# A change to a kernel

A Trainium2 kernel in raw Bass. Each change is traced through the code before it is run; then its result is given, and at the end why.

## The inputs

From the reference program:

~~~python
D_MODEL = 1024
BATCH = 1
SEQ = 256
DEPTH = 2
N_BIAS_HEADS = 8
N_BUCKETS = 32
MAX_DISTANCE = 128
Q_BLOCK = 128
NEG = -1e30
EPS = 1e-6
N_HEADS_A = 8
HEAD_DIM_A = 64
MOBA_BLOCK = 256
MOBA_TOPK = 3
LRU_WIDTH = D_MODEL // 2
LRU_BLOCKS = 8
LRU_BLOCK = LRU_WIDTH // LRU_BLOCKS
CONV_WIDTH = 4
LRU_C = 8.0
N_HEADS_C = 8
HEAD_DIM_C = D_MODEL // N_HEADS_C
N_KV_GROUPS = 2
HEADS_PER_GROUP = N_HEADS_C // N_KV_GROUPS
CMP_LEN = 32
CMP_STRIDE = 16
CMP_HIDDEN = 256
SEL_BLOCK = 64
SEL_TOPK = 16
WINDOW = 512
SEL_FORCE = 1e4
D_FF = 4 * D_MODEL
N_EVEN = (DEPTH + 1) // 2
N_ODD = DEPTH // 2
AB_IN = 3 * N_HEADS_A * HEAD_DIM_A + 2 * LRU_WIDTH
AB_OUT = N_HEADS_A * HEAD_DIM_A + LRU_WIDTH
C_KV = N_KV_GROUPS * HEAD_DIM_C
C_IN = N_HEADS_C * HEAD_DIM_C + 6 * C_KV + 3 * N_HEADS_C
C_OUT = N_HEADS_C * HEAD_DIM_C
kernel_name = 'hybrid_moba_rglru_nsa_trunk'
~~~

The reference program's inputs, by name, type and shape:

~~~text
x: float32 [1, 256, 1024]
rel_bias: float32 [32, 8]
ab_w_in: float32 [1, 1024, 2560]
ab_conv_w: float32 [1, 4, 512]
ab_conv_b: float32 [1, 512]
ab_w_rg: float32 [1, 8, 64, 64]
ab_b_rg: float32 [1, 512]
ab_w_ig: float32 [1, 8, 64, 64]
ab_b_ig: float32 [1, 512]
ab_lru_lambda: float32 [1, 512]
ab_w_out: float32 [1, 1024, 1024]
c_w_in: float32 [1, 1024, 2584]
c_cmp_pos_k: float32 [1, 32, 128]
c_cmp_pos_v: float32 [1, 32, 128]
c_cmp_k_w1: float32 [1, 4096, 256]
c_cmp_k_w2: float32 [1, 256, 128]
c_cmp_v_w1: float32 [1, 4096, 256]
c_cmp_v_w2: float32 [1, 256, 128]
c_w_out: float32 [1, 1024, 1024]
norm_mix_pre: float32 [2, 1024]
norm_mix_post: float32 [2, 1024]
norm_mlp_pre: float32 [2, 1024]
norm_mlp_post: float32 [2, 1024]
w_up: float32 [2, 1024, 4096]
w_down: float32 [2, 4096, 1024]
~~~

## The kernel

This version passes the check below. Parts that the changes do not touch are left out, as marked.

~~~python
import math
from contextlib import ExitStack
import numpy as np
import concourse.bass as bass
from concourse import mybir
F32 = mybir.dt.float32
F32R = mybir.dt.float32r
ALU = mybir.AluOpType
ACT = mybir.ActivationFunctionType
AX = mybir.AxisListType
P = 128
T = 256
TT = T // P
# ... lines 14 to 16 left out
HEADS = 8
# ... lines 18 to 22 left out
W = 512
CT = W // P
TAPS = 4
LRU_C = 8.0
DH_A = 64
DH_C = 128
GROUPS = 2
PER_GROUP = HEADS // GROUPS
CMP_LEN = 32
CMP_STRIDE = 16
NC = (T - CMP_LEN) // CMP_STRIDE + 1
CMP_HIDDEN = 256
NPAD = 32
BUCKETS = 32
# ... lines 37 to 41 left out
QS = (QS_A, QS_B, QS_C, QS_D)
# ... lines 43 to 49 left out
JOBS = 3 * HEADS
# ... lines 51 to 61 left out
def cmp_keys(i):
    return ((i + 1) * P - CMP_LEN) // CMP_STRIDE + 1
# ... lines 64 to 70 left out
KCMP_STEP, VCMP_STEP = (1 + next(s for s, units in FILL1.items() if (c, 1) in units) for c in (CMPK + 3, CMPV + 3))
def trunk(nc, x_in, w_stream, gains, lru_vec, lru_gate, rel_bias, bias_select, ident_in, gate_w,
          cmp_pos, cmp_w2, out):
    with ExitStack() as ctx:
        def sb(name, shape, dt=F32):
            return ctx.enter_context(nc.sbuf_tensor(name, shape, dt))
        def sem(name):
            return ctx.enter_context(nc.semaphore(name))
        raw = sb("raw", [P, RING, CHUNK])
        w_hi = sb("w_hi", [P, RING, CHUNK], F32R)
        w_lo = sb("w_lo", [P, RING, CHUNK], F32R)
        x = sb("x", [P, TT, D])
        tok = sb("tok", [P, TT, D])
        t_hi = sb("t_hi", [P, KT, T], F32R)
        t_lo = sb("t_lo", [P, KT, T], F32R)
        gain = sb("gain", [P, 2, D])
        toep = sb("toep", [P, HEADS, 3 * P])
        qT = sb("qT", [P, HEADS, T])
        kT = sb("kT", [P, 4, T])
        v = sb("v", [P, TT, W])
        xr = sb("xr", [P, CT, T + TAPS - 1])
        xc = tok[:, :, W:]
        decay = qT[:, CT:, :]
        def xc_tile(t):
            return xc[:, t // 2, (t % 2) * T:(t % 2 + 1) * T]
        def pairs(buf):
            return buf[:, :, :].rearrange("p (a b) t -> p a (b t)", a=2)
        rg = sb("rg", [P, CT, T])
        ig = sb("ig", [P, CT, T])
        lgate = ig[:, :, :].rearrange("p a t -> p (a t)").rearrange("p (w t n) -> p w t n", w=2, t=CT)
        mixb = sb("mixb", [P, CT, T])
        relu, square = rg[:, 0:2, :], rg[:, 2:4, :]
        cmp_in = rg
# ... lines 104 to 113 stand in the diff
        junk = sneg[:, :, :].rearrange("p a n -> p (a n)").bitcast(mybir.dt.bfloat16)[:, 0:D]
# ... lines 115 to 120 stand in the diff
        coef = sb("coef", [P, 2 * JOBS])
        stat = sb("stat", [P, 2, 4, 4 * TT])
        lvec = sb("lvec", [P, CT, 8])
        sp = sb("sp", [P, 6, CT])
        ident = sb("ident", [P, P])
        one_root = sb("one_root", [P, 1])
        table = sb("table", [BUCKETS + 1, HEADS])
        select = decay[0:BUCKETS + 1, 0:2, :].rearrange("p a t -> p (a t)")[:, 0:3 * P - 1]
        ext = mixb[0:HEADS, 0:2, :].rearrange("p a t -> p (a t)")[:, 0:3 * P - 1]
        xr_flat, ig_flat = (b[:, :, :].rearrange("p a t -> p (a t)") for b in (xr, ig))
        w2 = xr_flat[:, 2 * CMP_HIDDEN:2 * CMP_HIDDEN + 4 * P].rearrange("p (w t n) -> p w t n", w=2, t=2)
        gw = ig_flat[:, 0:KT * 3 * HEADS].rearrange("p (k n) -> p k n", k=KT)
        pos = ig_flat[:, CMP_LEN * GROUPS * NC:CMP_LEN * (GROUPS * NC + 2)].rearrange("p (w l) -> p w l", w=2)
        gw_hi = sb("gw_hi", [P, KT, 3 * HEADS], F32R)
        gw_lo = sb("gw_lo", [P, KT, 3 * HEADS], F32R)
        gates = sb("gates", [P, TT, 3 * HEADS])
        hkT = sb("hkT", [P, 2, GROUPS * NC])
        kcmp = lvec[:, :, :].rearrange("p t v -> p (t v)")[:, 0:GROUPS * NC]
        vcmp = ig_flat.rearrange("p (g n) -> p g n", g=GROUPS)
        cst = sb("cst", [P, TT, 4, HEADS])
        acc = ctx.enter_context(nc.psum_tensor("acc", [P, 4, 512], F32))
        wk = [ctx.enter_context(nc.psum_tensor(f"wk{i}", [P, 512], F32)) for i in range(4)]
        ext_dram = nc.dram_tensor("bias_rows", [HEADS, P, 3 * P - 1], F32, kind="Internal").ap()
        landed = [sem(f"landed{i}") for i in range(RING)]
        hi_ready, lo_ready = sem("hi_ready"), sem("lo_ready")
        half_done = sem("half_done")
        x_landed = [sem("x_landed0"), sem("x_landed1")]
        gain_landed = [sem("gain_post_landed"), sem("gain_pre_landed")]
        lru_landed, nsa_landed, small_landed, table_landed = (sem("lru_landed"), sem("nsa_landed"), sem("ident_landed"),
                                                              sem("table_landed"))
        ext_stored, toep_landed, out_stored = sem("ext_stored"), sem("toep_landed"), sem("out_stored")
        cleared, table_one, zeros = sem("cleared"), sem("table_one"), sem("zeros")
        ext_done, ext_read = sem("ext_done"), sem("ext_read")
        unit_done, unit_read = sem("unit_done"), sem("unit_read")
        post_sq, post_mul, post_std, x_ready = sem("post_sq"), sem("post_mul"), sem("post_std"), sem("x_ready")
        pre_std, xn_ready = sem("pre_std"), sem("xn_ready")
        xT_done, tT_hi, tT_ready = sem("xT_done"), sem("tT_hi"), sem("tT_ready")
        relu_ready, squared, h_ready = sem("relu_ready"), sem("squared"), sem("h_ready")
        sp_ready, xc_ready = sem("sp_ready"), sem("xc_ready")
        lru_gates_done, lru_gates = sem("lru_gates_done"), sem("lru_gates")
        decays, beta2_ready, beta_ready, ob_ready = sem("decays"), sem("beta2_ready"), sem("beta_ready"), sem("ob_ready")
        lru_b = sem("lru_b")
# ... lines 163 to 169 stand in the diff
        oc_ready = sem("oc_ready")
        oT_done, oT_hi, oT_ready = sem("oT_done"), sem("oT_hi"), sem("oT_ready")
        gelu_ready = sem("gelu_ready")
        act_step, dve_step = sem("act_step"), sem("dve_step")
        def unit_bank(c, half):
            return acc[:, half, :] if c - 1 in OPENS.values() else wk[half]
        def job(k):
# ... lines 177 to 179 left out
            g = head // PER_GROUP
            return head, DH_C, 0, head, GROUPS * branch + g, (GROUPS * branch + g) * DH_C
        block = ctx.enter_context(nc.Block())
        @block.sync
        def _(eng):
# ... lines 185 to 189 left out
            eng.dma_start(ident[:, :], ident_in).then_inc(small_landed, 16)
# ... lines 191 to 194 left out
            with eng.Fori(0, CHUNKS // RING - 1) as j:
                for c in range(RING):
                    eng.wait_ge(lo_ready, j * RING + (c + 1))
                    eng.dma_start(raw[:, c, :], w_stream[bass.ds(j * RING + (RING + c), 1)]
                                  .rearrange("o p f -> (o p) f")).then_inc(landed[c], 16)
            for i in range(TT):
                for half in range(2):
                    cols = slice(half * 512, (half + 1) * 512)
# ... lines 203 to 206 left out
        def _(eng):
            def load_gain(which, row):
                eng.dma_start(gain[:, which, :], bass.AP(gains.tensor, row * D, [[0, P], [1, D]]))\
                   .then_inc(gain_landed[which], 16)
# ... lines 211 to 215 left out
            eng.dma_start(lvec[:, :, :], lru_vec).then_inc(lru_landed, 16)
            eng.dma_start(lgate, lru_gate).then_inc(lru_landed, 16)
            eng.memset(xr[:, :, 0:TAPS - 1], 0.0).then_inc(cleared, 1)
            eng.wait_ge(ext_read, 1)
            eng.dma_start(ext_dram, bass.AP(ext.tensor, ext.offset, [list(ext.ap[0]), [0, P], list(ext.ap[1])]))\
               .then_inc(ext_stored, 16)
            eng.wait_ge(ext_stored, 16)
            rows = 3 * P - 1
# ... lines 224 to 238 left out
        def _(eng):
            def hi(c, load, used):
# ... lines 241 to 243 left out
                nc.scalar.activation(w_hi[:, c, :], raw[:, c, :], ACT.Copy).then_inc(hi_ready, 1)
# ... lines 245 to 248 left out
            def link(ins):
                steps[0] += 1
                ins.then_inc(act_step, 1)
                eng.wait_ge(act_step, steps[0])
            def post(b, i):
# ... lines 254 to 262 left out
                nc.scalar.activation(std, second, ACT.Sqrt, scale=1.0 / D, bias=share).then_inc(post_std, 1)
            def pre(b, i):
# ... lines 265 to 276 left out
                nc.scalar.activation(std, second, ACT.Sqrt, scale=1.0 / D, bias=share).then_inc(pre_std, 1)
            def turned(b, i):
                for half in range(2):
                    eng.wait_ge(xT_done, 2 * (TT * b + i) + half + 1)
                    nc.scalar.activation(t_hi[:, 4 * half:4 * half + 4, i * P:(i + 1) * P],
                                         wk[2 + half][:, :].rearrange("p (k t) -> p k t", k=4),
                                         ACT.Copy).then_inc(tT_hi, 1)
# ... lines 284 to 290 left out
            def evacuate(c, half):
                u = unit_of(c, half)
                src = unit_bank(c, half)[:, 0:T]
                func, scale = ACT.Copy, 1.0
# ... lines 295 to 300 left out
                elif c in (QA, QB):
                    dst, scale = qT[:, c - QA + half, :], -DH_A ** -0.5
# ... lines 303 to 306 left out
                elif c in QS:
                    dst, scale = qT[:, 2 * QS.index(c) + half, :], -DH_C ** -0.5
# ... lines 309 to 315 left out
                nc.scalar.activation(dst, src, func, scale=scale).then_inc(unit_read, 1)
            def exps(k):
                eng.wait_ge(sneg_ready, k + 1)
                if k >= 2:
                    eng.wait_ge(pT_done, k - 1)
                for i, (a, n) in enumerate(((0, P), (P, 2 * P))):
                    e = nc.scalar.activation(prob[:, k % 2, a:a + n], sneg[:, k % 2, a:a + n], ACT.Exp,
                                             scale=-1.0, bias=mneg[:, 2 * k + i:2 * k + i + 1],
                                             accum_out=sums[:, 2 * k + i:2 * k + i + 1])
                e.then_inc(exp_done, 1)
            def mlp(first, unit0):
                def relus(c, u, j4=0):
                    for s in range(2):
# ... lines 329 to 331 left out
                        nc.scalar.activation(relu[:, s, :], wk[s][:, 0:T], ACT.Relu).then_inc(unit_read, 1)
# ... lines 333 to 344 left out
            def o_parts(before, groups):
                for n, (i, half, bank) in enumerate(groups, before):
                    eng.wait_ge(oT_done, n + 1)
                    nc.scalar.activation(t_hi[:, 4 * half:4 * half + 4, i * P:(i + 1) * P],
                                         wk[bank][:, :].rearrange("p (k t) -> p k t", k=4),
                                         ACT.Copy).then_inc(oT_hi, 1)
# ... lines 351 to 360 left out
            for c in range(V0, QB):
                split(c + LEAD)
                if c == V0 + 1:
                    eng.wait_ge(sp_ready, 1)
                    nc.scalar.activation(sp[:, 1, :], sp[:, 0, :], ACT.Exp).then_inc(sp_ready, 1)
                for half in range(2):
                    evacuate(c, half)
            def lru(s):
                if s == 0:
                    eng.wait_ge(lru_gates_done, 1)
                    for w in range(2):
# ... lines 372 to 391 stand in the diff
            for k in range(JOBS0):
                for c, half in FILL0.get(k, []):
                    if half == 0:
                        split(c + LEAD)
# ... lines 396 to 400 left out
            for a in range(2):
                gated = xr[:, 2 * a:2 * a + 2, 0:T]
                nc.scalar.activation(gated, gated, ACT.Gelu_apprx_tanh).then_inc(gelu_ready, 1)
# ... lines 404 to 411 left out
                split(c + LEAD)
                for half in range(2):
                    evacuate(c, half)
            for i in range(TT):
# ... lines 416 to 422 stand in the diff
                exps(k)
                for c, half in FILL1.get(k, []):
                    if c < CMPK:
                        evacuate(c, half)
# ... lines 427 to 440 stand in the diff
                split(c + LEAD)
            boundary(3)
            mlp(MLP1, UNIT_MLP1)
            for i in range(TT):
                post(4, i)
        @block.vector
        def _(eng):
            steps = [0]
            def link(ins):
                steps[0] += 1
                ins.then_inc(dve_step, 1)
                eng.wait_ge(dve_step, steps[0])
# ... lines 453 to 459 left out
            def post(b, i):
# ... lines 461 to 465 left out
                nc.vector.tensor_tensor(tok[:, i, 512:], acc[:, 2 * i + 1, :], gain[:, 0, 512:], ALU.mult)\
                  .then_inc(post_mul, 1)
                eng.wait_ge(post_sq, k + 1)
                link(nc.vector.tensor_tensor(tok[:, i, 0:512], acc[:, 2 * i, :], gain[:, 0, 0:512], ALU.mult))
                eng.wait_ge(post_std, k + 1)
                link(nc.vector.reciprocal(std, std))
                for half in range(2):
                    cols = slice(half * 512, (half + 1) * 512)
                    nc.vector.scalar_tensor_tensor(out=x[:, i, cols], in0=tok[:, i, cols], scalar=std,
                                                   in1=x[:, i, cols], op0=ALU.mult, op1=ALU.add).then_inc(x_ready, 1)
            def pre(b, i):
# ... lines 477 to 487 left out
                nc.vector.tensor_scalar(diag[:, i, :], ident[:, :], std, None, ALU.mult).then_inc(xn_ready, 1)
            def turned(b, i):
                for half in range(2):
                    eng.wait_ge(tT_hi, 2 * (TT * b + i) + half + 1)
                    dst = slice(4 * half, 4 * half + 4), slice(i * P, (i + 1) * P)
                    nc.vector.tensor_tensor(t_lo[:, dst[0], dst[1]],
                                            wk[2 + half][:, :].rearrange("p (k t) -> p k t", k=4),
# ... lines 495 to 503 left out
            def scores(k):
# ... lines 505 to 508 left out
                for i, (a, n) in enumerate(((0, P), (P, 2 * P))):
                    s = nc.vector.tensor_tensor_reduce(
                        out=sneg[:, k % 2, a:a + n], in0=wk[2 + k % 2][:, a:a + n],
                        in1=toep[:, head, a:a + n], scale=1.0, scalar=3.0e38, op0=ALU.add, op1=ALU.min,
                        accum_out=mneg[:, 2 * k + i:2 * k + i + 1])
                s.then_inc(sneg_ready, 1)
# ... lines 515 to 519 left out
            def head_out(k):
# ... lines 521 to 525 left out
                if k >= JOBS0:
                    branch = 1 + (k - JOBS0) // HEADS
                    eng.wait_ge(gates_ready, TT)
                    link(nc.vector.tensor_tensor(c2, c2, gates[:, :, 3 * head + branch], ALU.mult))
                eng.wait_ge(pv_done, k + 1)
                for i in range(TT):
                    dst = tok[:, i, head * d:(head + 1) * d]
                    src = acc[:, 2 + k % 2, i * T:i * T + d]
                    if k < 2 * HEADS:
                        o = nc.vector.tensor_scalar(dst, src, coef[:, 2 * k + i:2 * k + i + 1], None, ALU.mult)
# ... lines 536 to 543 stand in the diff
            def pipeline(first, last, fill, extra):
                for s in range(first, last + 2):
                    if s < last:
                        scores(s)
                    if first <= s - 1 < last:
# ... lines 549 to 555 left out
            def squares(slot, s, read, sq):
# ... lines 557 to 559 left out
                nc.vector.tensor_tensor(h_hi[:, slot, :], relu[:, s, :], relu[:, s, :], ALU.mult)
                nc.vector.tensor_tensor(square[:, s, :], relu[:, s, :], relu[:, s, :], ALU.mult)\
                  .then_inc(squared, 1)
                eng.wait_ge(squared, sq + 1)
                nc.vector.tensor_tensor(h_lo[:, slot, :], square[:, s, :], h_hi[:, slot, :].bitcast(F32),
# ... lines 565 to 583 left out
            def o_parts(before, groups):
                for n, (i, half, bank) in enumerate(groups, before):
                    eng.wait_ge(oT_hi, n + 1)
                    dst = slice(4 * half, 4 * half + 4), slice(i * P, (i + 1) * P)
                    nc.vector.tensor_tensor(t_lo[:, dst[0], dst[1]],
                                            wk[bank][:, :].rearrange("p (k t) -> p k t", k=4),
# ... lines 590 to 599 left out
            for c in range(V0, QB):
                split(c + LEAD)
                if c == V0:
                    lam = lvec[:, :, 7]
                    eng.wait_ge(lru_landed, 32)
                    nc.vector.scalar_tensor_tensor(out=sp[:, 0, :], in0=lam, scalar=-1.0, in1=lam, op0=ALU.mult,
                                                   op1=ALU.min).then_inc(sp_ready, 1)
# ... lines 607 to 609 left out
                if c == XR:
                    eng.wait_ge(sp_ready, 2)
                    link(nc.vector.tensor_scalar(sp[:, 2, :], sp[:, 1, :], 2.0, None, ALU.add))
                    link(nc.vector.reciprocal(sp[:, 2, :], sp[:, 2, :]))
                    link(nc.vector.tensor_tensor(sp[:, 1, :], sp[:, 1, :], sp[:, 2, :], ALU.mult))
                    link(nc.vector.tensor_tensor(sp[:, 2, :], sp[:, 1, :], sp[:, 1, :], ALU.mult))
                    link(nc.vector.memset(sp[:, 3, :], 1.0 / 17))
                    for odd in range(15, 0, -2):
                        link(nc.vector.tensor_tensor(sp[:, 3, :], sp[:, 3, :], sp[:, 2, :], ALU.mult))
                        link(nc.vector.tensor_scalar(sp[:, 3, :], sp[:, 3, :], 1.0 / odd, None, ALU.add))
                    link(nc.vector.tensor_tensor(sp[:, 3, :], sp[:, 3, :], sp[:, 1, :], ALU.mult))
                    link(nc.vector.tensor_scalar(sp[:, 3, :], sp[:, 3, :], 2.0 * LRU_C, None, ALU.mult))
                    link(nc.vector.tensor_scalar(sp[:, 2, :], lam, -LRU_C, 0.0, ALU.mult, ALU.max))
                    link(nc.vector.tensor_tensor(sp[:, 3, :], sp[:, 3, :], sp[:, 2, :], ALU.add))
                    nc.vector.tensor_scalar(sp[:, 4, :], sp[:, 3, :], -1.0, None, ALU.mult)
# ... lines 625 to 656 stand in the diff
                tiles, feats = slice(2 * a, 2 * a + 2), slice(CT + 2 * a, CT + 2 * a + 2)
                eng.wait_ge(gelu_ready, a + 1)
                link(nc.vector.tensor_tensor(rg[:, tiles, :], xc[:, a, :].rearrange("p (b t) -> p b t", b=2),
                                             xr[:, tiles, 0:T], ALU.mult))
                link(nc.vector.tensor_copy(t_hi[:, feats, :], rg[:, tiles, :]))
                nc.vector.tensor_tensor(t_lo[:, feats, :], rg[:, tiles, :], t_hi[:, feats, :].bitcast(F32),
# ... lines 663 to 669 left out
            eng.wait_ge(nsa_landed, 48)
            link(nc.vector.tensor_copy(gw_hi[:, :, :], gw))
            nc.vector.tensor_tensor(gw_lo[:, :, :], gw, gw_hi[:, :, :].bitcast(F32), ALU.subtract)\
              .then_inc(gw_ready, 1)
            for c in range(Q1, QS_B):
# ... lines 675 to 681 stand in the diff
                    eng.wait_ge(flat_ready, 1)
                for g in range(GROUPS):
                    s = src[:, g, :]
# ... lines 685 to 717 stand in the diff
                if i == 0:
                    eng.wait_ge(cs_done, 1)
                link(nc.vector.tensor_tensor(s_i, cmp_scored[:, i, :, 0:n], cmp_bias[i], ALU.add))
                link(nc.vector.tensor_reduce(cst[:, i, 0, :], s_i, AX.X, ALU.min))
                m = cst[:, i, 0, :]
                nc.vector.tensor_tensor(s_i, s_i, bass.AP(m.tensor, m.offset, [list(m.ap[0]), [1, HEADS], [0, n]]),
                                        ALU.subtract).then_inc(cs_ready, 1)
            def cmp_probs(i):
                e_i = ce[:, i, :, 0:cmp_keys(i)]
                eng.wait_ge(ce_exp, i + 1)
                nc.vector.scalar_tensor_tensor(out=e_i, in0=cmp_bias[i], scalar=MASKED / 10, in1=e_i,
                                               op0=ALU.is_lt, op1=ALU.mult).then_inc(ce_ready, 1)
                eng.wait_ge(ce_ready, i + 1)
                link(nc.vector.tensor_reduce(cst[:, i, 1, :], e_i, AX.X, ALU.add))
                link(nc.vector.tensor_scalar(cst[:, i, 1, :], cst[:, i, 1, :], 1e-30, None, ALU.max))
                link(nc.vector.reciprocal(cst[:, i, 2, :], cst[:, i, 1, :]))
# ... lines 734 to 740 stand in the diff
                    o = nc.vector.scalar_tensor_tensor(out=dst, in0=wk[2 * i + g][:, j * P:(j + 1) * P],
                                                       scalar=cst[:, i, 3, h:h + 1], in1=dst,
                                                       op0=ALU.mult, op1=ALU.add)
                o.then_inc(oc_ready, 1)
            cmp_scored = wk[0][:, 0:T].rearrange("p (i h n) -> p i h n", i=TT, h=HEADS)
            cmp_bias = [toep[:, :, CMP_LEN - 1:P:CMP_STRIDE], toep[:, :, P + CMP_LEN - 1::CMP_STRIDE]]
            flattened = next(s for s, units in FILL1.items() if (VC, 1) in units)
            def extra(s):
                units = FILL1.get(s, [])
                for which in range(2):
# ... lines 751 to 778 stand in the diff
            boundary(3)
            mlp(MLP1, UNIT_MLP1)
            for i in range(TT):
                post(4, i)
        @block.tensor
        def _(eng):
            PASSES = ((0, 0), (1, 0), (0, 1))
            t_part, w_part, h_part = (t_hi, t_lo), (w_hi, w_lo), (h_hi, h_lo)
            def group(psum, lhsT, rhs, n, before=lambda k: None):
                for k in range(n):
                    before(k)
                    for a, w in PASSES:
                        m = nc.tensor.matmul(psum, lhsT(k, a, w), rhs(k, a, w), start=k == 0 and (a, w) == (0, 0),
                                             stop=k == n - 1 and (a, w) == PASSES[-1])
# ... lines 793 to 795 left out
            def up_unit(slot, half, bank, before=lambda k: None):
                return group(wk[bank][:, 0:T],
# ... lines 798 to 809 left out
            def products(i, slot, r0, part, first=False, last=False):
                for half in range(2):
                    for r in range(2):
                        for a, w in PASSES:
                            m = nc.tensor.matmul(
# ... lines 815 to 818 left out
                                stop=last and r == 1 and (a, w) == PASSES[-1])
# ... lines 820 to 866 left out
            def transposed_o(groups, ready):
                for i, half, bank in groups:
                    ready(i)
                    for q in range(4):
                        k = 4 * half + q
                        m = nc.tensor.transpose(wk[bank][:, q * P:(q + 1) * P], tok[:, i, k * P:(k + 1) * P],
                                                ident[:, :])
                    m.then_inc(oT_done, 1)
            def scores(k):
                head, d, p0, qs, ks, v0 = job(k)
                eng.wait_ge(unit_read, unit_of(last_chunk(k), 1) + 1)
                if k >= 2:
                    eng.wait_ge(sneg_ready, k - 1)
                bank = wk[2 + k % 2]
                q, kk = qT[p0:p0 + d, qs, :], kT[p0:p0 + d, ks, :]
                nc.tensor.matmul(bank[:, 0:P], q[:, 0:P], kk[:, 0:P], start=True, stop=True)
                nc.tensor.matmul(bank[:, P:3 * P], q[:, P:T], kk, start=True, stop=True).then_inc(scores_done, 1)
            def turn(k):
# ... lines 885 to 887 left out
                for n in range(3):
                    m = nc.tensor.transpose(acc[:, k % 2, n * P:(n + 1) * P], prob[:, k % 2, n * P:(n + 1) * P],
                                            ident[:, :])
                m.then_inc(pT_done, 1)
            def values(k):
                head, d, p0, qs, ks, v0 = job(k)
                eng.wait_ge(pT_ready, k + 1)
                if k >= 2:
                    eng.wait_ge(o_ready, k - 1)
# ... lines 897 to 899 left out
                nc.tensor.matmul(bank[:, T:T + d], pt[:, P:2 * P], v[:, 0, v0:v0 + d], start=True, stop=False)
                nc.tensor.matmul(bank[:, T:T + d], pt[:, 2 * P:3 * P], v[:, 1, v0:v0 + d], start=False, stop=True)\
# ... lines 902 to 913 left out
            def cmp_unit(c, half):
                if c < CMPK:
                    return unit(c, half)
                which, at = divmod(c - CMPK, 4)
                if half == 0:
                    eng.wait_ge(lo_ready, c + 1)
                if at == 0 and half == 0:
                    eng.wait_ge(flat_ready, which + 1)
# ... lines 922 to 940 stand in the diff
                if which == 0:
                    for t in range(2):
                        m = nc.tensor.matmul(wk[0][:, P:P + GROUPS * NC], w2[:, 0, t, :], hkT[:, t, :],
                                             start=t == 0, stop=t == 1)
                else:
                    for g in range(GROUPS):
                        for t in range(2):
                            m = nc.tensor.matmul(wk[1][:, T + g * P:T + (g + 1) * P],
                                                 hvT[:, t, g, :, :].rearrange("p j n -> p (j n)"),
                                                 w2[:, 1, t, :], start=t == 0, stop=t == 1)
                m.then_inc(kv_done, 1)
# ... lines 952 to 974 left out
            eng.wait_ge(small_landed, 16)
            opening(0)
            eng.wait_ge(table_landed, 32)
            nc.tensor.matmul(acc[0:HEADS, 3, 0:3 * P - 1], table[:, :], select, start=True, stop=True)\
# ... lines 979 to 985 stand in the diff
                    m = nc.tensor.matmul(acc[:, t, w * T:(w + 1) * T], lgate[:, w, t, :], xc_tile(t),
                                         start=True, stop=True)
            m.then_inc(lru_gates_done, 1)
            def extra0(s):
                if s == 0:
                    eng.wait_ge(lru_gates, 8)
            pipeline(0, JOBS0, FILL0, unit, extra0)
            transposed_o(((0, 0, 2), (1, 0, 3)), lambda i: eng.wait_ge(o_ready, JOBS0))
            eng.wait_ge(ob_ready, 1)
            out_chunk(OUT0, CT, True)
            eng.wait_ge(ob_ready, 2)
            out_chunk(OUT0 + 1, CT + 2, False)
# ... lines 998 to 1000 left out
            keep_clock(12, ident[:, :])
# ... lines 1002 to 1007 left out
            for i in range(TT):
                group(wk[2 + i][:, 0:3 * HEADS], lambda k, a, w: t_part[a][:, k, i * P:(i + 1) * P],
                      lambda k, a, w: (gw_hi, gw_lo)[w][:, k, :], KT).then_inc(gates_done, 1)
            eng.wait_ge(gates_ready, TT)
            def extra(s):
                if s == KCMP_STEP:
                    hidden_turned(0)
                if s == KCMP_STEP + 1:
                    compressed(0)
                if s == KCMP_STEP + 2:
                    eng.wait_ge(kv_ready, 1)
                    for i in range(TT):
                        for h in range(HEADS):
                            g, at = h // PER_GROUP, (i * HEADS + h) * 16
# ... lines 1022 to 1031 stand in the diff
                            at = (i * GROUPS + g) * P
# ... lines 1033 to 1050 stand in the diff
            eng.wait_ge(oT_ready, 6)
            products(1, OUT1 % RING, 0, t_part, True).then_inc(half_done, 1)
            out_chunk(OUT1 + 1, 2, False)
            closing(OUT1 + 2, (4, 6), t_part)
            turned(3, 0)
            keep_clock(12, ident[:, :])
            turned(3, 1)
            mlp(3, MLP1, UNIT_MLP1)
def bucket_rows():
    exact = BUCKETS // 2
    rows = np.zeros((BUCKETS + 1, 3 * P - 1), np.float32)
    for j in range(3 * P - 1):
        n = T - 1 - j
        if n < 0:
            rows[BUCKETS, j] = MASKED
        elif n < exact:
            rows[n, j] = -1.0
        else:
            large = exact + int(math.log(n / exact) / math.log(128 / exact) * (BUCKETS - exact))
            rows[min(large, BUCKETS - 1), j] = -1.0
    return rows
# ... lines 1072 to 1074 left out
def rows(w):
    return w.reshape(-1, 2, P, D).transpose(0, 2, 1, 3).reshape(-1, P, 2 * D)
def places(w):
    return w.reshape(-1, 8, P, CMP_HIDDEN).transpose(0, 2, 1, 3).reshape(-1, P, CHUNK)
def kernel(**inputs):
# ... lines 1080 to 1085 left out
    def mlp_stream(layer):
        up, down = columns(a["w_up"][layer]), rows(a["w_down"][layer])
# ... lines 1088 to 1091 left out
    def q_part(j):
        return columns(c_in[:, j * GROUPS * DH_C:(j + 1) * GROUPS * DH_C])
# ... lines 1094 to 1129 left out
~~~

## The check

Each version is built for the chip and then run in the instruction-level simulator with its race detector on. The run must end, and the outputs must be finite and agree with the reference within bounds. A version can fail by a data race, a semaphore race, a deadlock, NaN or inf, wrong values, a read of memory that it has not written, or a refusal by the build. The simulator fills memory that was never written with NaN and refuses most reads of bytes that still belong to an earlier tile.

## Change 1, to the kernel above

~~~diff
--- before.py
+++ after.py
@@ -104,10 +104,9 @@
         hidden = xr[:, :, :].rearrange("p a t -> p (a t)")[:, 0:2 * CMP_HIDDEN].rearrange("p (w n) -> p w n", w=2)
         hvT = mixb[:, 0:2, :].rearrange("p t (g j n) -> p t g j n", g=GROUPS, j=PER_GROUP)
         ce = mixb[:, 2:4, :].rearrange("p i (h n) -> p i h n", h=HEADS)
-        flat_hi = sb("flat_hi", [P, 2, CMP_LEN * GROUPS * NC], F32R)
-        flat_lo = sb("flat_lo", [P, 2, CMP_LEN * GROUPS * NC], F32R)
-        h_hi, h_lo = (f[:, :, :].rearrange("p w n -> p (w n)")[:, 0:4 * T].rearrange("p (s t) -> p s t", s=4)
-                      for f in (flat_hi, flat_lo))
+        flat = sb("flat", [P, 2, CMP_LEN, 2, GROUPS * NC], F32R)
+        h_flat = flat[:, :, :, :, :].rearrange("p w l a n -> p (w l a n)")[:, 0:8 * T]
+        h_hi, h_lo = (h_flat[:, n * 4 * T:(n + 1) * 4 * T].rearrange("p (s t) -> p s t", s=4) for n in range(2))
         sneg = sb("sneg", [P, 2, 3 * P])
         prob = sb("prob", [P, 2, 3 * P])
         diag = prob[:, :, 0:P]
@@ -115,6 +114,7 @@
         pT = sb("pT", [P, 2, 3 * P])
         rg_flat = rg[:, :, :].rearrange("p a t -> p (a t)")
         cs = rg_flat[:, 0:T].rearrange("p (i h n) -> p i h n", i=TT, h=HEADS)
+        halves_sum = rg_flat[0:2 * GROUPS * NC, 3 * T:3 * T + GROUPS * NC]
         cpT = rg_flat[:, T:3 * T].rearrange("p (i g t) -> p i g t", i=TT, g=GROUPS)
         mneg = sb("mneg", [P, 2 * JOBS])
         sums = sb("sums", [P, 2 * JOBS])
@@ -163,7 +163,7 @@
         scores_done, sneg_ready, exp_done = sem("scores_done"), sem("sneg_ready"), sem("exp_done")
         pT_done, pT_ready, pv_done, o_ready = sem("pT_done"), sem("pT_ready"), sem("pv_done"), sem("o_ready")
         gw_ready, gates_done, gates_ready = sem("gw_ready"), sem("gates_done"), sem("gates_ready")
-        flat_ready, cmp_gelu = sem("flat_ready"), sem("cmp_gelu")
+        flat_ready, cmp_product = sem("flat_ready"), sem("cmp_product")
         hT_done, hT_ready, kv_done, kv_ready = sem("hT_done"), sem("hT_ready"), sem("kv_done"), sem("kv_ready")
         cs_done, cs_ready, ce_exp, ce_ready = sem("cs_done"), sem("cs_ready"), sem("ce_exp"), sem("ce_ready")
         cpT_done, cpT_ready, cpv_done = sem("cpT_done"), sem("cpT_ready"), sem("cpv_done")
@@ -372,20 +372,20 @@
                         for t in range(CT):
                             nc.scalar.activation((rg, ig)[w][:, t, :], acc[:, t, w * T:(w + 1) * T],
                                                  ACT.Sigmoid, bias=lvec[:, t, 5 + w:6 + w]).then_inc(lru_gates, 1)
-                if s == 1:
-                    eng.wait_ge(lru_gates, 8)
-                    eng.wait_ge(sp_ready, 3)
-                    eng.wait_ge(ext_stored, 16)
-                    for w in range(2):
-                        for t in range(CT):
-                            nc.scalar.activation((decay, mixb)[w][:, t, :], rg[:, t, :], ACT.Exp,
-                                                 scale=sp[:, 4 + w, t:t + 1]).then_inc(decays, 1)
-                if s == 2:
+                if s in (1, 2):
+                    if s == 1:
+                        eng.wait_ge(lru_gates, 8)
+                        eng.wait_ge(sp_ready, 3)
+                        eng.wait_ge(ext_stored, 16)
+                    for t in range(CT):
+                        nc.scalar.activation((decay, mixb)[s - 1][:, t, :], rg[:, t, :], ACT.Exp,
+                                             scale=sp[:, 3 + s, t:t + 1]).then_inc(decays, 1)
+                if s == 3:
                     eng.wait_ge(decays, 2 * CT)
                     for t in range(CT):
                         nc.scalar.activation(rg[:, t, :], rg[:, t, :], ACT.Tanh, scale=sp[:, 3, t:t + 1])\
                           .then_inc(decays, 1)
-                if s == 3:
+                if s == 4:
                     eng.wait_ge(beta2_ready, 1)
                     nc.scalar.activation(mixb[:, :, :], mixb[:, :, :], ACT.Sqrt).then_inc(beta_ready, 1)
             lru(0)
@@ -416,7 +416,24 @@
                 eng.wait_ge(gates_done, i + 1)
                 nc.scalar.activation(gates[:, i, :], wk[2 + i][:, 0:3 * HEADS], ACT.Sigmoid)\
                   .then_inc(gates_ready, 1)
+            def cmp_hidden(which):
+                eng.wait_ge(hT_done, which + 1)
+                for t in range(2):
+                    src = wk[which][:, t * NPAD:t * NPAD + GROUPS * NC]
+                    if which == 0:
+                        o = nc.scalar.activation(hkT[:, t, :], src, ACT.Gelu_apprx_tanh)
+                    else:
+                        s4 = bass.AP(src.tensor, src.offset,
+                                     [list(src.ap[0]), [NC, GROUPS], [0, PER_GROUP], [1, NC]])
+                        o = nc.scalar.activation(hvT[:, t, :, :, 0:NC], s4, ACT.Gelu_apprx_tanh)
+                o.then_inc(hT_ready, 1)
             for k in range(JOBS0, JOBS):
+                if k == KCMP_STEP + 3:
+                    for i in range(TT):
+                        n = cmp_keys(i)
+                        eng.wait_ge(cs_ready, i + 1)
+                        nc.scalar.activation(ce[:, i, :, 0:n], cs[:, i, :, 0:n], ACT.Exp, scale=-1.0)\
+                          .then_inc(ce_exp, 1)
                 for c, half in FILL1.get(k, []):
                     if half == 0:
                         split(c + LEAD)
@@ -427,14 +444,18 @@
                     elif half == 1 and c in (CMPK + 3, CMPV + 3):
                         which = (c - CMPK) // 4
                         eng.wait_ge(half_done, 2 * c + 2)
-                        nc.scalar.activation(hidden[0:GROUPS * NC, which, :], wk[which][0:GROUPS * NC, 0:CMP_HIDDEN],
-                                             ACT.Gelu_apprx_tanh).then_inc(cmp_gelu, 1)
-                if k == KCMP_STEP + 3:
-                    for i in range(TT):
-                        n = cmp_keys(i)
-                        eng.wait_ge(cs_ready, i + 1)
-                        nc.scalar.activation(ce[:, i, :, 0:n], cs[:, i, :, 0:n], ACT.Exp, scale=-1.0)\
-                          .then_inc(ce_exp, 1)
+                        nc.scalar.activation(hidden[0:2 * GROUPS * NC, which, :],
+                                             wk[which][0:2 * GROUPS * NC, 0:CMP_HIDDEN], ACT.Copy)\
+                          .then_inc(cmp_product, 1)
+                if k == KCMP_STEP:
+                    cmp_hidden(0)
+            cmp_hidden(1)
+            eng.wait_ge(kv_done, 2)
+            for j in range(PER_GROUP):
+                rows = slice(j * NPAD, (j + 1) * NPAD)
+                nc.scalar.activation(vcmp[rows, :, j * P:(j + 1) * P],
+                                     wk[1][rows, T:2 * T].rearrange("p (g d) -> p g d", g=GROUPS), ACT.Copy)\
+                  .then_inc(kv_ready, 1)
             load_sqrt()
             o_parts(2, [(i, half, 2 * i + half) for i in range(TT) for half in range(2)])
             for c in range(OUT1, MLP1):
@@ -536,8 +557,6 @@
                     else:
                         if i == 0:
                             eng.wait_ge(o_ready, k - HEADS + 1)
-                        if i == 0 and k == JOBS - 1:
-                            eng.wait_ge(oc_ready, 1)
                         o = nc.vector.scalar_tensor_tensor(out=dst, in0=src, scalar=coef[:, 2 * k + i:2 * k + i + 1],
                                                            in1=dst, op0=ALU.mult, op1=ALU.add)
                 o.then_inc(o_ready, 1)
@@ -625,32 +644,35 @@
                     nc.vector.tensor_scalar(sp[:, 5, :], sp[:, 3, :], -2.0, None, ALU.mult).then_inc(sp_ready, 1)
                 if c == QA:
                     eng.wait_ge(unit_read, unit_of(XR + 1, 1) + 1)
-                    for t in range(CT):
-                        link(nc.vector.tensor_scalar(xc_tile(t), xr[:, t, 0:T], lvec[:, t, 0:1],
-                                                     lvec[:, t, 4:5], ALU.mult, ALU.add))
-                        for tap in range(1, TAPS):
-                            o = nc.vector.scalar_tensor_tensor(out=xc_tile(t), in0=xr[:, t, tap:tap + T],
-                                                               scalar=lvec[:, t, tap:tap + 1], in1=xc_tile(t),
-                                                               op0=ALU.mult, op1=ALU.add)
-                            if tap < TAPS - 1:
-                                link(o)
-                        o.then_inc(xc_ready, 1)
+                    for tap in range(TAPS):
+                        for t in range(CT):
+                            if tap == 0:
+                                o = nc.vector.tensor_scalar(xc_tile(t), xr[:, t, 0:T], lvec[:, t, 0:1],
+                                                            lvec[:, t, 4:5], ALU.mult, ALU.add)
+                            else:
+                                o = nc.vector.scalar_tensor_tensor(out=xc_tile(t), in0=xr[:, t, tap:tap + T],
+                                                                   scalar=lvec[:, t, tap:tap + 1], in1=xc_tile(t),
+                                                                   op0=ALU.mult, op1=ALU.add)
+                        if tap < TAPS - 1:
+                            link(o)
+                    o.then_inc(xc_ready, 1)
             def recurrence(s):
                 if s == 1:
                     eng.wait_ge(lru_gates, 8)
                     link(nc.vector.tensor_tensor(pairs(ig), pairs(ig), xc, ALU.mult))
-                elif s == 2:
+                elif s == 3:
                     eng.wait_ge(decays, 3 * CT)
                     nc.vector.scalar_tensor_tensor(out=mixb[:, :, :], in0=mixb[:, :, :], scalar=1.0,
                                                    in1=rg[:, :, :], op0=ALU.add, op1=ALU.mult)\
                       .then_inc(beta2_ready, 1)
-                elif s == 3:
+                elif s == 4:
                     eng.wait_ge(beta_ready, 1)
                     link(nc.vector.tensor_tensor(ig[:, :, :], ig[:, :, :], mixb[:, :, :], ALU.mult))
-                elif 4 <= s < 4 + CT:
-                    t = s - 4
-                    link(nc.vector.tensor_tensor_scan(xc_tile(t), decay[:, t, :], ig[:, t, :], 0.0,
-                                                      ALU.mult, ALU.add))
+                elif 5 <= s < 5 + CT // 2:
+                    for t in (2 * (s - 5), 2 * (s - 5) + 1):
+                        o = nc.vector.tensor_tensor_scan(xc_tile(t), decay[:, t, :], ig[:, t, :], 0.0,
+                                                         ALU.mult, ALU.add)
+                    link(o)
             eng.wait_ge(toep_landed, 32)
             pipeline(0, JOBS0, FILL0, recurrence)
             for a in range(2):
@@ -675,7 +697,7 @@
                 split(c + LEAD)
             def flatten(which):
                 src = cmp_in[:, 2 * which:2 * which + 2, :]
-                flat = ig[:, :, :].rearrange("p a t -> p (a t)")[:, 0:CMP_LEN * GROUPS * NC]\
+                blocks_f32 = ig[:, :, :].rearrange("p a t -> p (a t)")[:, 0:CMP_LEN * GROUPS * NC]\
                     .rearrange("p (l g n) -> p l g n", l=CMP_LEN, g=GROUPS)
                 eng.wait_ge(unit_read, unit_of((KC, VC)[which], 1) + 1)
                 if which == 1:
@@ -685,33 +707,12 @@
                     blocks = bass.AP(s.tensor, s.offset, [list(s.ap[0]), [1, CMP_LEN], [CMP_STRIDE, NC]])
                     p = pos[:, which, :]
                     emb = bass.AP(p.tensor, p.offset, [list(p.ap[0]), [1, CMP_LEN], [0, NC]])
-                    o = nc.vector.tensor_tensor(flat[:, :, g, :], blocks, emb, ALU.add)
+                    o = nc.vector.tensor_tensor(blocks_f32[:, :, g, :], blocks, emb, ALU.add)
                 link(o)
-                flat1 = flat.rearrange("p l g n -> p (l g n)")
-                link(nc.vector.tensor_copy(flat_hi[:, which, :], flat1))
-                nc.vector.tensor_tensor(flat_lo[:, which, :], flat1, flat_hi[:, which, :].bitcast(F32),
+                flat1 = blocks_f32.rearrange("p l g n -> p l (g n)")
+                link(nc.vector.tensor_copy(flat[:, which, :, 0, :], flat1))
+                nc.vector.tensor_tensor(flat[:, which, :, 1, :], flat1, flat[:, which, :, 0, :].bitcast(F32),
                                         ALU.subtract).then_inc(flat_ready, 1)
-            def cmp_hidden(which):
-                eng.wait_ge(hT_done, which + 1)
-                for t in range(2):
-                    src = wk[which][:, t * NPAD:t * NPAD + GROUPS * NC]
-                    if which == 0:
-                        o = nc.vector.tensor_copy(hkT[:, t, :], src)
-                    else:
-                        s4 = bass.AP(src.tensor, src.offset,
-                                     [list(src.ap[0]), [NC, GROUPS], [0, PER_GROUP], [1, NC]])
-                        o = nc.vector.tensor_copy(hvT[:, t, :, :, 0:NC], s4)
-                o.then_inc(hT_ready, 1)
-            def cmp_kv(which):
-                eng.wait_ge(kv_done, which + 1)
-                if which == 0:
-                    nc.vector.tensor_copy(kcmp[:, :], wk[0][:, P:P + GROUPS * NC]).then_inc(kv_ready, 1)
-                else:
-                    for j in range(PER_GROUP):
-                        rows = slice(j * NPAD, (j + 1) * NPAD)
-                        o = nc.vector.tensor_copy(vcmp[rows, :, j * P:(j + 1) * P],
-                                                  wk[1][rows, T:2 * T].rearrange("p (g d) -> p g d", g=GROUPS))
-                    o.then_inc(kv_ready, 1)
             def cmp_scores(i):
                 n = cmp_keys(i)
                 s_i = cs[:, i, :, 0:n]
@@ -734,7 +735,7 @@
                 link(nc.vector.tensor_tensor(cst[:, i, 3, :], cst[:, i, 2, :], gates[:, i, 0::3], ALU.mult))
             def cmp_out(i):
                 eng.wait_ge(cpv_done, i + 1)
-                eng.wait_ge(o_ready, JOBS - 1 + i)
+                eng.wait_ge(o_ready, JOBS)
                 for h in range(HEADS):
                     g, j = divmod(h, PER_GROUP)
                     dst = tok[:, i, h * P:(h + 1) * P]
@@ -751,28 +752,26 @@
                     if ((KC, VC)[which], 1) in units:
                         flatten(which)
                 if s == flattened + 1:
+                    n = GROUPS * NC
+                    nc.vector.tensor_tensor(halves_sum, ident[0:2 * n, 0:n], ident[0:2 * n, n:2 * n], ALU.add)
                     link(nc.vector.memset(ig[:, :, :], 0.0))
-                if s == KCMP_STEP:
-                    cmp_hidden(0)
                 if s == KCMP_STEP + 1:
-                    cmp_kv(0)
+                    eng.wait_ge(kv_done, 1)
+                    nc.vector.tensor_copy(kcmp[:, :], wk[0][:, P:P + GROUPS * NC]).then_inc(kv_ready, 1)
                 if s == KCMP_STEP + 2:
                     for i in range(TT):
                         cmp_scores(i)
-                if s == KCMP_STEP + 4:
+                if s == KCMP_STEP + 3:
                     for i in range(TT):
                         cmp_probs(i)
-                if s == VCMP_STEP:
-                    cmp_hidden(1)
-                if s == VCMP_STEP + 1:
-                    cmp_kv(1)
+                if s == KCMP_STEP + 4:
                     eng.wait_ge(cpT_done, 1)
                     nc.vector.tensor_copy(cpT, wk[0][:, :].rearrange("p (i g t) -> p i g t", i=TT, g=GROUPS))\
                       .then_inc(cpT_ready, 1)
-                if s >= JOBS:
-                    cmp_out(s - JOBS)
             link(nc.vector.memset(mixb[:, :, :], 0.0))
             pipeline(JOBS0, JOBS, FILL1, extra)
+            for i in range(TT):
+                cmp_out(i)
             o_parts(2, [(i, half, 2 * i + half) for i in range(TT) for half in range(2)])
             for c in range(OUT1, MLP1):
                 split(c + LEAD)
@@ -922,19 +921,18 @@
                     eng.wait_ge(unit_read, unit_of(KW, 1) + 1)
                 for q in range(4):
                     place = 8 * at + 4 * half + q
-                    for a, w in PASSES:
-                        m = nc.tensor.matmul(wk[which][0:GROUPS * NC, 0:CMP_HIDDEN],
-                                             (flat_hi, flat_lo)[a][:, which, place * GROUPS * NC:(place + 1) * GROUPS * NC],
+                    for w in range(2):
+                        m = nc.tensor.matmul(wk[which][0:2 * GROUPS * NC, 0:CMP_HIDDEN],
+                                             flat[:, which, place, :, :].rearrange("p a n -> p (a n)"),
                                              weights(c % RING, w)[:, 4 * half + q, :],
-                                             start=place == 0 and (a, w) == (0, 0),
-                                             stop=place == CMP_LEN - 1 and (a, w) == PASSES[-1])
+                                             start=(place, w) == (0, 0), stop=(place, w) == (CMP_LEN - 1, 1))
                 m.then_inc(half_done, 1)
             def hidden_turned(which):
-                eng.wait_ge(cmp_gelu, which + 1)
+                eng.wait_ge(cmp_product, which + 1)
                 for t in range(2):
-                    m = nc.tensor.transpose(wk[which][:, t * NPAD:t * NPAD + GROUPS * NC],
-                                            hidden[0:GROUPS * NC, which, t * P:(t + 1) * P],
-                                            ident[0:GROUPS * NC, 0:GROUPS * NC])
+                    m = nc.tensor.matmul(wk[which][:, t * NPAD:t * NPAD + GROUPS * NC],
+                                         hidden[0:2 * GROUPS * NC, which, t * P:(t + 1) * P], halves_sum,
+                                         start=True, stop=True)
                 m.then_inc(hT_done, 1)
             def compressed(which):
                 eng.wait_ge(hT_ready, which + 1)
@@ -979,7 +977,7 @@
               .then_inc(ext_done, 1)
             for c in range(XR, QB):
                 chunk(c)
-            eng.wait_ge(xc_ready, CT)
+            eng.wait_ge(xc_ready, 1)
             eng.wait_ge(lru_landed, 32)
             for t in range(CT):
                 for w in range(2):
@@ -1022,10 +1020,7 @@
                             m = nc.tensor.matmul(wk[0][:, at:at + NC], qT[:, h, i * P:(i + 1) * P],
                                                  kcmp[:, g * NC:(g + 1) * NC], start=True, stop=True)
                     m.then_inc(cs_done, 1)
-                if s == VCMP_STEP:
-                    hidden_turned(1)
-                if s == VCMP_STEP + 1:
-                    compressed(1)
+                if s == KCMP_STEP + 4:
                     eng.wait_ge(ce_ready, TT)
                     for i in range(TT):
                         for g in range(GROUPS):
@@ -1033,18 +1028,20 @@
                             m = nc.tensor.transpose(wk[0][:, at:at + P], ce[:, i, g * PER_GROUP:(g + 1) * PER_GROUP, :]
                                                     .rearrange("p h n -> p (h n)"), ident[:, :])
                     m.then_inc(cpT_done, 1)
+                if s == VCMP_STEP:
+                    hidden_turned(1)
                 if s == JOBS:
-                    eng.wait_ge(kv_ready, 2)
-                    eng.wait_ge(cpT_ready, 1)
-                    eng.wait_ge(sneg_ready, JOBS)
-                    for i in range(TT):
-                        for g in range(GROUPS):
-                            m = nc.tensor.matmul(wk[2 * i + g][:, :], cpT[:, i, g, :], vcmp[:, g, :],
-                                                 start=True, stop=True)
-                        m.then_inc(cpv_done, 1)
+                    compressed(1)
             pipeline(JOBS0, JOBS, FILL1, cmp_unit, extra)
-            transposed_o(((0, 0, 0), (0, 1, 1)), lambda i: eng.wait_ge(o_ready, JOBS))
-            transposed_o(((1, 0, 2), (1, 1, 3)), lambda i: eng.wait_ge(oc_ready, TT))
+            eng.wait_ge(kv_ready, 1 + PER_GROUP)
+            eng.wait_ge(cpT_ready, 1)
+            eng.wait_ge(sneg_ready, JOBS)
+            for i in range(TT):
+                for g in range(GROUPS):
+                    m = nc.tensor.matmul(wk[2 * i + g][:, :], cpT[:, i, g, :], vcmp[:, g, :], start=True, stop=True)
+                m.then_inc(cpv_done, 1)
+            transposed_o([(i, half, 2 * i + half) for i in range(TT) for half in range(2)],
+                         lambda i: eng.wait_ge(oc_ready, i + 1))
             eng.wait_ge(oT_ready, 4)
             eng.wait_ge(lo_ready, OUT1 + 1)
             products(0, OUT1 % RING, 0, t_part, True).then_inc(half_done, 1)
~~~

### Trace

1. Hunks in order.
   - flat_hi and flat_lo become one tile flat [P, 2, 32, 2, 30] F32R. h_hi and h_lo become its first 2048 columns.
   - halves_sum is a new view of rg_flat, rows 0:60, columns 768:798. cmp_gelu is renamed cmp_product.
   - lru spreads over steps 1 to 4. Scalar gains cmp_hidden and the vcmp copies, and the ce Exp moves ahead of the splits. One oc_ready wait goes.
   - The convolution runs taps outside, and recurrence is renumbered. flatten writes flat, and Vector loses cmp_hidden and cmp_kv.
   - cmp_out waits for all jobs and moves after the pipeline. cmp_probs and the cpT copy come earlier.
   - The tensor queue has a 60-column stationary, a matmul in place of a transpose, a new xc_ready count, earlier ce transposes, a later compressed(1), and one transposed_o over four groups.

2. Sizes. NC = 224 // 16 + 1 = 15, so GROUPS*NC = 30. flat holds 2*32*2*30 = 3840 words, and the old pair held 2*1920 = 3840, so no space grows. h_flat takes 8*256 = 2048 of the 3840. h_hi is 0:1024 and h_lo 1024:2048, which are disjoint. Both are used only by the MLPs, as before, and flat only between them.

3. Does flatten address flat correctly? `flat1` is [P, 32, 30], and `flat[:, which, :, 0, :]` is [P, 32, 30] with row step 60. The copy is linked before the subtraction reads it back. The local scratch is now `blocks_f32`, so `flat` inside the function is the outer tile. The matmul's `flat[:, which, place, :, :]` is 60 contiguous columns: hi in 0:30, lo in 30:60.

4. Product arithmetic. Per place, w = 0 and 1 accumulate into wk[which][0:60, 0:256]. The start falls on (0,0) and the stop on (31,1). Rows 0:30 hold hi·(w_hi + w_lo) and rows 30:60 hold lo·(w_hi + w_lo). Their sum includes one more small term than before. 60 columns and 256 moving columns fit one bank.

5. halves_sum. `ident[0:60, 0:30] + ident[0:60, 30:60]` is 1 where p = j or p = j + 30. The matmul with lhsT hidden[0:60, 128 columns] gives [128, 30], hi plus lo, transposed. Both operands are plain F32 with 60 partitions from 0. Gelu now follows the sum, so the nonlinearity still sees the full product.

6. Is halves_sum clear of other users of rg? cs is 0:256 and cpT 256:768. Columns 768:1024 are tile 3 of cmp_in, which flatten(1) reads at step flattened, linked. The write comes at flattened + 1. Later rg writers in this layer are cs and cpT, both below 768. The second MLP's square comes after all of this on the tensor queue.

7. What orders that write before the tensor read? It has no increment of its own, but the linked memset behind it completes after it on the strict FIFO Vector queue. The tensor queue at KCMP_STEP has passed waits on sneg_ready and pT_ready, raised by later Vector instructions if flattened + 1 lies before KCMP_STEP. FILL1 and the tensor pipeline body are left out. The names suggest that VC precedes the four CMPK chunks by several units, since cmp_unit already waits for KW. This remains the least closed point.

8. Scalar's waits at KCMP_STEP. cmp_product is raised in the step before (KCMP_STEP = 1 + that step). The tensor queue then does hidden_turned(0), and Scalar, at the end of k = KCMP_STEP, waits hT_done >= 1. hidden_turned needs only that earlier product, and exps(k) was already issued, so no printed cycle appears. compressed(0) at +1 waits hT_ready 1, then writes wk[0][:, 128:158] after Scalar has read columns 0:62.

9. The chain to ce. Vector copies kcmp at +1 and raises kv_ready to 1. The tensor queue scores at +2, and Vector runs cmp_scores at +2, raising cs_ready to 2. Scalar at the start of k = +3 waits on cs_ready 1 and 2, which need only step +2 work. Vector's cmp_probs at +3 waits ce_exp. The tensor queue at +4 waits ce_ready 2 and overwrites wk[0], whose scores Vector read before ce_ready. Vector copies cpT at +4. Each wait is met by an earlier position on the other queue.

10. Could a padding column hold stale data? `hvT[:, t, :, :, 0:NC]` and `ce[..., 0:n]` leave columns to the linked memset of mixb before the pipeline. That memset precedes every Vector signal leading to the new Scalar writes. The broadcast source, [15, 2], [0, 4], [1, 15], matches the [2, 4, 15] destination.

11. The tail. hidden_turned(1) at VCMP_STEP precedes compressed(1) at JOBS, even when the two steps are equal, by code order. Scalar's cmp_hidden(1) comes after its loop and meets hT_done 2. The matmuls write wk[1][:, 256:512], and kv_done reaches 2. Four Scalar copies read rows 0, 32, 64 and 96 and write vcmp, whose other cells were zeroed at flattened + 1.

12. kv_ready now has two writers. The wait for 1 can be met only by Vector, because the Scalar increments follow kv_done 2, which the tensor queue issues after that wait. The final wait is 1 + 4 = 5, so all increments are needed. There is no ambiguity.

13. Banks at the end. The cpv matmuls for i = 0 write wk[0] and wk[1], after cpT_ready and kv_ready 5 release them. Those for i = 1 write wk[2] and wk[3], after sneg_ready 24. transposed_o for i waits oc_ready i + 1, when Vector has finished with wk[2i], wk[2i+1] and tok row i. The order (0,0), (0,1), (1,0), (1,1) matches both o_parts lists starting at oT_done 3.

14. The removed oc_ready wait protected job 23's accumulation from cmp_out(0). cmp_out now follows the pipeline and waits o_ready 24, so the additions are serial and the wait is not missed.

15. LRU. s = 1 writes decay with sp row 4 (4 increments), s = 2 writes mixb with row 5 (8), and s = 3 waits 8, then Tanh reaches 12. Vector at s = 3 waits 12 and raises beta2_ready. Scalar at s = 4 takes the root, and Vector at s = 4 waits beta_ready. Steps 5 and 6 scan tiles 0,1 and 2,3. How lru is called is left out, but a call at k or k + 1 gives no cycle. ext_stored is still awaited before mixb is overwritten.

16. Convolution. In each tap the four tiles are independent, and the link on tile 3 covers the three earlier ones by FIFO order. flatten relies on the same property with its last `link(o)`, and the Trainium skill calls the Vector queue strict FIFO. Tap 3 raises xc_ready once, matching `eng.wait_ge(xc_ready, 1)`. Scans of different tiles share no bytes.

17. Weighing. No printed line gives a fault. The riskiest new access is the tensor read of halves_sum, closed by the linked memset followed by Vector signals that the tensor queue awaits, with left-out step tables in between. The forecast is a pass, with some doubt over those tables and hidden users of the changed semaphores.

Verdict before the run: it passes the check (chance of passing: 83 in 100).

### Result

The version passed the check.

## Why change 1 passed

A near version failed with a data race:

~~~text
PsumBankConflict: PSUM bank conflict (core 0): DVE READ(wk0) and the earlier PE WRITE(wk0) both use PSUM bank 4, partitions 0-31, and nothing orders them: the earlier instruction is PE instruction #2713 and engine DVE is only synchronized with PE instructions through #2707.
Prior Instruction I-4235 :  PE Matmult out=[dt.float32@wk0_set+384:[[512, 128], [1, 128]]] in=[dt.float32@ident_set:[[128, 128], [1, 128]], dt.float32@tok_set+384:[[2048, 128], [1, 128]]] start_tensor_calc=True stop_tensor_calc=True is_transpose=True tile_size=(128, 128) tile_position=(0, 0)  update:S[oT_done]++1
[cut]
~~~

From that version to this one:

~~~diff
--- before.py
+++ after.py
@@ -1041,6 +1041,6 @@
                     m = nc.tensor.matmul(wk[2 * i + g][:, :], cpT[:, i, g, :], vcmp[:, g, :], start=True, stop=True)
                 m.then_inc(cpv_done, 1)
-            transposed_o(((0, 0, 0), (0, 1, 1)), lambda i: eng.wait_ge(o_ready, JOBS))
-            transposed_o(((1, 0, 2), (1, 1, 3)), lambda i: eng.wait_ge(oc_ready, TT))
+            transposed_o([(i, half, 2 * i + half) for i in range(TT) for half in range(2)],
+                         lambda i: eng.wait_ge(oc_ready, i + 1))
             eng.wait_ge(oT_ready, 4)
             eng.wait_ge(lo_ready, OUT1 + 1)
~~~

The place that the near version broke was the tail, where `transposed_o` reuses banks that `cmp_out` is still reading. The cpv matmuls leave token tile 0's result in `wk[0]` and `wk[1]`. Vector's `cmp_out(0)` reads them after `cpv_done` and raises `oc_ready` only at its end. Rows `(i, half, 2 * i + half)` send tile 0's transposes back into those two banks, so `lambda i: eng.wait_ge(oc_ready, i + 1)` must hold them.

The near version waited only on `o_ready` at JOBS for tile 0. Vector raises that count in the last job, and `cmp_out` now runs after the pipeline, so the count says nothing about its reads. Its message names that pair: a Vector read of wk0 and a PE transpose writing `wk0_set+384` that updates `oT_done`, in bank 4, with nothing ordering them. The transpose is the group's fourth, its input at `tok_set+384`, a row tile `cmp_out(0)` also writes.

In the kernel before the change, job JOBS - 1 first did `eng.wait_ge(oc_ready, 1)`, so `o_ready` at JOBS implied `cmp_out(0)` was done. The change removes that wait.

The rule is in the message: two engines on one PSUM bank and one 32-partition quadrant need an order. The PSUM page agrees, adding that hardware raises an error rather than arbitrating.

The trace in hindsight. The forecast was right, and step 13 decided it: `oc_ready` i + 1 holds the transposes until Vector has finished the banks and the tok row. Step 14 is incomplete rather than false: the old place of `cmp_out(0)`, ahead of job JOBS - 1 on Vector, also made `o_ready` at JOBS carry `cmp_out(0)`'s completion to the tensor queue.

Step 6 is false in "The second MLP's square comes after all of this on the tensor queue": `square` is written by `nc.vector.tensor_tensor`.

Steps 7 and 15 rested on left-out lines (FILL1, the pipeline body, the calls of `lru`). The pass settles the order of `halves_sum` and the LRU schedule for the simulator only; a chip run is not run.

To carry over. When a consumer is moved after a pipeline and a wait inside the last job is removed, check every other queue that relied on that job's count to imply the consumer was done, above all where it refills the same PSUM banks.
